# A change to a kernel

A Trainium2 kernel in raw Bass. Each change is traced through the code before it is run; then its result is given, and at the end why.

## The inputs

From the reference program:

~~~python
D_MODEL = 1024
BATCH = 1
SEQ = 256
DEPTH = 2
N_MEM = 256
EPS = 1e-6
A_WIDTH = 512
CONV_WIDTH = 3
POOL_WINDOWS = (2, 4, 8, 16)
POOL_GROUP = 128
B_WIDTH = 512
C_HEADS = 8
C_LATENT = 128
C_HEAD_DIM = 64
IDX_HEADS = 8
IDX_DIM = 64
DSA_TOPK_MAX = 256
Q_BLOCK = 128
REL_BUCKETS = 32
REL_MAX_DIST = 128
D_HEADS = 4
D_KEY = 128
D_VAL = 128
CHUNK = 64
X_HEADS = 4
X_HEAD_DIM = 256
N_KEYS = 128
N_EXPERTS = 16384
PEER_HEADS = 8
PEER_QDIM = 256
PEER_HALF = 128
PEER_TOPK = 16
PEER_BLOCK = 128
EVEN_SPLITS = (512, 512, 512, 512)
ODD_SPLITS = (1024, 128, 512, 64, 8, 512, 512, 512, 512)
EVEN_IN = 2048
ODD_IN = 3784
MIX_WIDTH = 1024
BLOCK = 128
MLA_HEADS = 8
MLA_Q_LORA = 256
MLA_KV_LORA = 128
MLA_NOPE = 64
MLA_ROPE = 32
MLA_V = 64
ROPE_BASE = 10000.0
DIL_HEADS = 8
DIL_HEAD_DIM = 64
DIL_PATTERNS = ((128, 1), (512, 4), (2048, 16))
SWA_Q_HEADS = 16
SWA_KV_HEADS = 2
SWA_HEAD_DIM = 64
SWA_WINDOW = 128
D_FF = -(-8 * D_MODEL // (3 * 256)) * 256
N_ODD = DEPTH // 2
def setup_inputs(seed=0):
    out = dict(first_inputs(seed))
    for name, value in second_inputs(seed + 1).items():
        if name != "x":
            out[name + "_2"] = value
    return out
def setup_inputs(seed=0):
    import zlib
    import numpy as np
    out = dict(_drawn_inputs(seed))
    spreads = {}
    factors = {'even_pool_scale': 2.901,
     'odd_kv_norm': 8.0,
     'odd_hg_norm': 6.684,
     'mem_norm': 5.988,
     'xattn_norm': 7.456,
     'peer_norm': 4.487,
     'e_q_norm_2': 7.498,
     'e_kv_norm_2': 4.002,
     'ffn_norm_2': 2.745,
     'o_sinks_2': 3.558}
    for name, (base, spread) in spreads.items():
        noise = np.random.default_rng([zlib.crc32(name.encode()), seed]).standard_normal(out[name].shape)
        drawn = base * np.exp(spread * noise) if base else spread * noise
        out[name] = __import__('jax').numpy.asarray(drawn.astype(out[name].dtype))
    for name, factor in factors.items():
        out[name] = (out[name] * factor).astype(out[name].dtype)
    return out
~~~

## The kernel

This version passes the check below. Parts that the changes do not touch are left out, as marked.

~~~python
from contextlib import ExitStack
import concourse.bass as bass
from concourse import mybir
import numpy as np
P = 128
T = 256
NT = T // P
D = 1024
DC = D // P
EPS = 1e-6
BLK = 1024
SLOTS = 2
NBUF = 4
BANKS = 4
ALL_BANKS = 8
# ... lines 16 to 18 left out
N_KEYS = 128
# ... lines 20 to 22 left out
D_FF = 2816
# ... lines 24 to 42 left out
NORMS = [("mix0", DC, "mix_norm", 0), ("mem", DC, "mem_norm", 0), ("x0", DC, "xattn_norm", 0),
# ... lines 44 to 47 left out
NORM_NO = {n[0]: i for i, n in enumerate(NORMS)}
ADDS = {"mix0": "even_out", "x0": "x0o", "peer0": None, "mix1": "odd_out", "x1": "x1o", "peer1": None,
        "mix2": "e_out", "ffn0": "ffn0d", "mix3": "o_out", "ffn1": "ffn1d"}
def attention_items(kind):
    heads = {"x0": 4, "x1": 4, "dsa": 8, "mla": 16, "swa": 16}[kind]
# ... lines 53 to 58 stand in the diff
        groups.append((key, reader))
    def lin(name, n, reader, per=1):
        for m in range(n):
# ... lines 62 to 97 left out
    def peer(l):
# ... lines 99 to 106 left out
                for f in range(2):
                    g((p + "s", tt, b, f), "act")
        if l == 0:
# ... lines 110 to 120 stand in the diff
        g(("even_in", m), "act")
        blocks.append((("even_in", m, 0), ("even_in", m)))
        if m == 7:
# ... lines 124 to 209 left out
def build_stacks(nc, x, mem, vecs, cst, w_stream, iw_w, sinks, rel_bias, c_cnt, c_neg, c_masks, c_bucket,
                 c_rope, c_dil, c_swa, out):
    groups, blocks = plan_groups()
    NO = {key: n for n, (key, _) in enumerate(groups)}
    BNO = {key: n for n, (key, _) in enumerate(blocks)}
    reader = ["dve" if r == "both" else r for _, r in groups]
    both_no = {key: n for n, key in enumerate(key for key, r in groups if r == "both")}
    assert len(NO) == len(groups) and len(BNO) == len(blocks)
    seen, rank = {"act": 0, "dve": 0}, []
    for r in reader:
        seen[r] += 1
# ... lines 221 to 228 stand in the diff
        turn = (turn + 1) % ALL_BANKS
    with ExitStack() as ctx:
        def sb(name, shape, dt=F32):
            return ctx.enter_context(nc.sbuf_tensor(name, shape, dt))
        def sem(name):
            return ctx.enter_context(nc.semaphore(name))
        def stage(*wanted):
            with ExitStack() as scope:
                held = [scope.enter_context(nc.sbuf_tensor(name, [P] + list(shape), dt)) for name, shape, dt in wanted]
                return [t[tuple([slice(None)] * (len(w[1]) + 1))] for t, w in zip(held, wanted)]
        AR = 32768 - DC * T
        h = stage(("h_before", [AR], F32), ("h", [DC, T], F32))[1]
        (gates,) = stage(("gates", [N_KEYS, T], F32))
# ... lines 242 to 278 left out
        hg_o = hg_A.rearrange("p (a b) -> p a b", a=4)
        ml_cq, ml_ckv, ml_kr, ml_qB, ml_kB, ml_vB, ml_nH, ml_nL, ml_q, ml_k, ml_vA, ml_rope, ml_t, ml_neg, \
            ml_dil, ml_nf = stage(
# ... lines 282 to 288 left out
                                          ("sw_bias", [32, 256], F32))
        ff_s, ff_f, ff_aH, ff_aL = stage(("ff_s", [2, 256], F32), ("ff_f", [2, 256], F32),
                                         ("ff_aH", [FC, 256], F32R), ("ff_aL", [FC, 256], F32R))
# ... lines 292 to 305 stand in the diff
        snk = sb("snk", [P, 16])
# ... lines 307 to 317 stand in the diff
        hn, memn, pr_q, wgt = (hnH, hnL), (memH, memL), (pr_qH, pr_qL), (wgtH, wgtL)
        ident, ones, iota = con[:, 0:128], con[:, 128:256], con[:, 256:384]
        def V(name, c):
            return vec[:, VOFF[name] + c:VOFF[name] + c + 1]
# ... lines 322 to 326 left out
        group_done = sem("group_done")
        read_by = {"act": sem("read_by_act"), "dve": sem("read_by_dve")}
        bank_high = sem("bank_high")
        slot_in = [sem(f"slot_in{i}") for i in range(SLOTS)]
        w_high, w_low = sem("w_high"), sem("w_low")
        v_done = sem("v_done")
        values, highs = sem("values"), sem("highs")
        sq_done, hn_done, h_ready = sem("sq_done"), sem("hn_done"), sem("h_ready")
        chain_v, chain_a = sem("chain_v"), sem("chain_a")
        x_in, mem_in, con_in, cst_in, cnt_in, odd_in_s, rb_in, ml_in, sw_in = [
            sem(n) for n in ("x_in", "mem_in", "tables_in", "small_weights_in", "cnt_in", "odd_consts_in", "relb_in", "mla_consts_in",
                             "swa_bias_in")]
        h_parked, h_back_in, kv_back_in = [sem(n) for n in ("h_parked", "h_back_in", "x1_kv_back_in")]
        kv_parked = [sem(f"x1_kv_parked{i}") for i in range(2)]
        zero_done, ev_y, pooled = sem("zero_done"), sem("ev_y"), sem("pooled")
# ... lines 342 to 347 stand in the diff
        ho_sq_s, silu_s, hg_y = sem("ho_squares"), sem("hg_silu"), sem("hg_y")
        ckv_sq_s, ckvn_s, rel_used = sem("ckv_sq"), sem("ckvn"), sem("rel_used")
        cq_sq_s, mla_n, mla_qk, ff_low = sem("cq_sq"), sem("mla_normed"), sem("mla_qk"), sem("ff_low")
        eps_set, sink_set = sem("eps_set"), sem("sink_set")
        out_done = sem("out_done")
        def freed_by(b):
# ... lines 354 to 375 stand in the diff
            return ring[:, b // 2 % SLOTS, b % 2 * BLK:(b % 2 + 1) * BLK]
        fed = {}
        def feed(eng, n):
            if id(eng) not in fed:
                return
            nxt, split, own = fed[id(eng)]
            while nxt < len(blocks) and (nxt < NBUF or last_read(nxt - NBUF) < n):
                if own(nxt):
                    split(eng, nxt)
                nxt += 1
            fed[id(eng)][0] = nxt
        def read_of(eng, key):
            n = NO[key]
            feed(eng, n)
            eng.wait_ge(read_by[reader[n]], rank[n])
# ... lines 391 to 395 left out
        for kind in ("x0", "dsa", "x1", "mla", "swa"):
# ... lines 397 to 413 left out
        def probs_done(eng, kind, j):
            if kind in ("x0", "x1"):
                read_of(eng, (kind, "S", j))
            else:
                feed(eng, NO[(kind, "S", j)])
# ... lines 419 to 425 stand in the diff
        block = ctx.enter_context(nc.Block())
        @block.sync
        def _(sp):
# ... lines 429 to 433 left out
            for p in range(SLOTS):
                sp.dma_start(ring[:, p, :], w_stream[p]).then_inc(slot_in[p], 16)
            with sp.Fori(1, npairs // SLOTS) as i:
                for slot in range(SLOTS):
                    sp.wait_ge(w_low, i * (2 * SLOTS) + (2 * slot + 2 - 2 * SLOTS))
                    sp.dma_start(ring[:, slot, :].unsqueeze(1), w_stream[bass.ds(i * SLOTS + slot, 1)].rearrange(
                        "a p n -> p a n")).then_inc(slot_in[slot], 16)
# ... lines 441 to 445 left out
        def _(pool):
            pool.dma_start(mem_raw, mem).then_inc(mem_in, 16)
            for dst, src in ((iww[:, :, :], iw_w), (snk[:, :], sinks),
# ... lines 449 to 455 stand in the diff
                pool.wait_ge(read_by["dve"], rank[NO[(f"x{l}o", DC - 1)]])
                pool.dma_start(h_dram[l], h).then_inc(h_parked, 16)
                fed[id(pool)] = [pools[l].start, split_low, lambda b: b in pools[l]]
                for m in range(8, 16):
                    feed(pool, NO[(f"peer{l}q", m)])
                if l == 0:
# ... lines 462 to 464 left out
                    for hh in range(2):
                        for tt in range(NT):
# ... lines 467 to 477 stand in the diff
            pool.dma_start(od_neg, c_neg).then_inc(odd_in_s, 16)
            pool.dma_start(hg_mask, c_masks).then_inc(odd_in_s, 16)
            pool.dma_start(hg_QL0.unsqueeze(1)[0:32, :, 0:512], c_bucket.unsqueeze(1)).then_inc(odd_in_s, 16)
# ... lines 481 to 491 left out
            for tt in range(NT):
                src = bass.AP(tensor=relb_dram.tensor, offset=T - 1 - tt * P, ap=[[8 * 512 - 1, P], [512, 8], [1, T]])
# ... lines 494 to 507 left out
        def _(pe):
            at = [0]
# ... lines 510 to 516 left out
            def reused(n):
                if before[n] is not None:
                    pe.wait_ge(read_by[reader[before[n]]], rank[before[n]])
# ... lines 520 to 525 left out
            def product(dst, left, right, start, stop):
                (lh, ll), (rh, rl) = left, right
                pe.matmul(dst, lh, rh, start=start, stop=False, skip_group_check=True)
                pe.matmul(dst, lh, rl, start=False, stop=False, skip_group_check=True)
                return pe.matmul(dst, ll, rh, start=False, stop=stop, skip_group_check=True)
            def both(pair, *ix):
                return pair[0][ix], pair[1][ix]
# ... lines 533 to 625 left out
            def peer(l):
                p = f"peer{l}"
                rms(p)
                for b in range(2):
                    lin(p + "q", range(8 * b, 8 * b + 8), hn, first=(lambda k: normed(p, k)) if b == 0 else None)
                    read_of(pe, (p + "q", 8 * b + 7))
                    for tt in range(NT):
                        for f in range(2):
                            ps = bank((p + "s", tt, b, f))
                            for j in range(4):
                                hp = 4 * f + j
                                last = product(ps[:, j * P:(j + 1) * P],
                                               both(pr_q, FULL, 8 * b + hp, slice(tt * P, (tt + 1) * P)),
                                               both(w((p + "key", b)), FULL, slice(hp * P, (hp + 1) * P)), True, True)
# ... lines 640 to 702 stand in the diff
                rms(f)
                for m in range(FC):
                    for s in range(2):
                        ps = bank((f + "gu", m, s))
                        blk = w((f + "gu", m, s))
# ... lines 708 to 712 left out
                        last.then_inc(group_done, 1)
# ... lines 714 to 815 left out
            for b in range(4):
                for e in range(2):
                    for s in range(2):
                        ps = bank(("uq", 2 * b + e, s))
                        blk = w(("uq", b))
# ... lines 821 to 856 left out
        def _(act):
            links, reads, splits = [0], [0], [0]
            fed[id(act)] = [0, split_high, lambda b: True]
            def link(ins):
                links[0] += 1
                ins.then_inc(chain_a, 1)
                act.wait_ge(chain_a, links[0])
            def take(key):
                assert reader[NO[key]] == "act" and rank[NO[key]] == reads[0] + 1, key
                reads[0] += 1
# ... lines 867 to 873 stand in the diff
                    read_of(act, key)
                else:
                    splits[0] += 1
                    act.wait_ge(values, splits[0])
                act.activation(dst, src, ACT.Copy).then_inc(highs, 1)
            def high_of(key, dst, scale=1.0, src=lambda ps: ps[:, 0:T]):
                ps = filled(act, key)
                act.activation(dst, src(ps), ACT.Copy, scale=scale).then_inc(bank_high, 1)
            def squares(name):
                i = NORM_NO[name]
                src = mem_raw if name == "mem" else h
# ... lines 885 to 905 left out
            def attention(kind):
# ... lines 907 to 937 left out
                for tt in range(NT):
                    for half in range(2):
                        high_of((kind, "OT", tt, half), att_OTH[:, half * 4:half * 4 + 4, tt * P:(tt + 1) * P],
                                src=lambda ps: ps[:, :].rearrange("p (a b) -> p a b", a=4))
# ... lines 942 to 955 left out
            def peer(l):
# ... lines 957 to 965 left out
                if l == 0:
# ... lines 967 to 970 left out
                    for hh in range(2):
                        for tt in range(NT):
# ... lines 973 to 1023 stand in the diff
                squares(f)
                for m in range(FC):
# ... lines 1026 to 1028 left out
                    act.activation(ff_s[:, m % 2, :], ps[:, 0:T], ACT.Silu).then_inc(read_by["act"], 1)
# ... lines 1030 to 1032 left out
            act.wait_ge(eps_set, 1)
# ... lines 1034 to 1037 left out
            for m in range(16):
                dst = ev_pv[:, m, 16:272] if m < 4 else (ev_u, ev_c, ev_b)[(m - 4) % 3][:, (m - 4) // 3, :]
# ... lines 1040 to 1132 left out
        def _(dve):
            links, reads, splits = [0], [0], [0]
            fed[id(dve)] = [0, split_low, lambda b: not any(b in r for r in pools)]
            def link(ins):
                links[0] += 1
                ins.then_inc(chain_v, 1)
                dve.wait_ge(chain_v, links[0])
            def take(key):
                assert reader[NO[key]] == "dve" and rank[NO[key]] == reads[0] + 1, key
                reads[0] += 1
# ... lines 1143 to 1149 stand in the diff
                return dve.tensor_tensor(dst, src, part.bitcast(F32), ALU.subtract)
            def low_of(key, dst, part, src=lambda ps: ps[:, 0:T]):
                ps = take(key)
                dve.wait_ge(bank_high, both_no[key] + 1)
                dve.tensor_tensor(dst, src(ps), part.bitcast(F32), ALU.subtract).then_inc(read_by["dve"], 1)
            def rms(name):
                _, _, gain, col = NORMS[NORM_NO[name]]
                src = mem_raw if name == "mem" else h
                dst = h if name == "final" else sq
                H, L = (memH, memL) if name == "mem" else hn
                whole = name in ("final", "final2")
# ... lines 1161 to 1167 stand in the diff
            def add(name):
                for m in range(DC):
                    ps = take((ADDS[name], m))
                    dve.tensor_tensor(h[:, m, :], h[:, m, :], ps[:, 0:T], ALU.add).then_inc(read_by["dve"], 1)
            def attention(kind):
# ... lines 1173 to 1213 left out
                for tt in range(NT):
                    for half in range(2):
                        place = (FULL, slice(half * 4, half * 4 + 4), slice(tt * P, (tt + 1) * P))
                        low_of((kind, "OT", tt, half), att_OTL[place], att_OTH[place],
                               src=lambda ps: ps[:, :].rearrange("p (a b) -> p a b", a=4))
            def peer(l):
# ... lines 1220 to 1272 left out
                for tt in range(NT):
                    dve.wait_ge(exps, NT * l + tt + 1)
                    link(dve.tensor_reduce(small[:, 32:40], pr_e[tt], AX.X, ALU.add))
                    link(dve.reciprocal(small[:, 40:48], small[:, 32:40]))
                    dve.tensor_tensor(pr_g[tt], pr_e[tt], spread(small[:, 40:48], 2, KTOP),
# ... lines 1278 to 1322 stand in the diff
                for c in range(DC):
                    dve.tensor_tensor(h[:, c, :], h_back[:, c, :], psacc[c // 2][:, (c % 2) * T:(c % 2 + 1) * T],
# ... lines 1325 to 1373 left out
            for j in range(4):
# ... lines 1375 to 1381 left out
                dve.tensor_tensor(ycat[:, j, :], ev_b[:, j, :], ev_z[:, j, :], ALU.mult).then_inc(values, 1)
            for j in range(4):
                low(ycatL[:, j, :], ycat[:, j, :], ycatH[:, j, :]).then_inc(ev_y, 1)
            for j in range(4):
                ps = take(("pool", j))
                dve.wait_ge(bank_high, both_no[("pool", j)] + 1)
                dve.scalar_tensor_tensor(ycatL[:, 4 + j, :], ps[:, 0:T], V("even_pool_scale", j),
                                         ycatH[:, 4 + j, :].bitcast(F32), ALU.mult,
                                         ALU.subtract).then_inc(read_by["dve"], 1)
            add("mix0")
            cross(0)
# ... lines 1393 to 1399 stand in the diff
                dve.tensor_scalar(od_iw[:, tt, :], ps[:, 0:8], 8 ** -0.5, None, ALU.mult).then_inc(read_by["dve"], 1)
            dve.wait_ge(odd_in_s, 48)
            dve.wait_ge(hg_sig, 1)
# ... lines 1403 to 1408 left out
            for tt in range(NT):
                for hd in range(8):
                    i = tt * 8 + hd
                    read_of(dve, ("is", tt, hd))
                    if hd == 0:
                        dve.tensor_scalar(od_sc[:, tt, :], od_rel[:, i % 2, :], od_iw[:, tt, 0:1], None,
                                          ALU.mult).then_inc(rel_used, 1)
# ... lines 1416 to 1461 left out
            dve.tensor_tensor(dk, A3[:, :, 0, P - 1:P].broadcast_to([P, 4, P]), A3[:, :, 0, :],
                              ALU.subtract).then_inc(hg_diff, 1)
# ... lines 1464 to 1469 left out
            dve.tensor_tensor(KX, dk, k3[:, :, 0, :], ALU.mult).then_inc(hg_prod, 1)
            keep_level(n - 1, LEVELS[-1])
            link(dve.tensor_scalar(od_sel, od_sc, -3.2e38, None, ALU.is_lt))
            link(dve.tensor_scalar(od_sel, od_sel, -1.0, -NEG, ALU.add, ALU.mult))
            link(dve.tensor_tensor(od_sel, od_sel, od_neg, ALU.add))
# ... lines 1475 to 1481 stand in the diff
            dve.wait_ge(rb_in, 32)
            attention("dsa")
# ... lines 1484 to 1493 left out
            dve.tensor_tensor(ml_t[r, 0, :], ml_kr[r, 0, :], ml_rope[r, 0, :], ALU.mult)
            link(dve.tensor_tensor(ml_t[r, 1, :], ml_kr[r, 1, :], ml_rope[r, 1, :], ALU.mult))
# ... lines 1496 to 1505 stand in the diff
            r = slice(0, 96)
            for hd in range(8):
                for s in range(2):
                    ps = take(("uq", hd, s))
                    dve.tensor_tensor(ml_t[r, s, :], ps[r, 0:T], ml_rope[r, s, :], ALU.mult).then_inc(read_by["dve"], 1)
                dve.wait_ge(read_by["dve"], reads[0])
# ... lines 1512 to 1524 left out
def _tables():
    f = np.float32
    tok = np.arange(T)
# ... lines 1528 to 1541 left out
    onehot = (np.arange(32)[:, None] == bucket[None, :]).astype(f)
# ... lines 1543 to 1578 left out
    groups, blocks = plan_groups()
    out = np.zeros((len(blocks), P, BLK), np.float32)
    for n, (key, _) in enumerate(blocks):
# ... lines 1582 to 1588 left out
        elif name in ("x0k", "x1k"):
            b = chunk(a["xattn_wkv"][int(name[1])], m)
        elif name in ("x0v", "x1v"):
            wv = a["xattn_wkv"][int(name[1])][:, D + m * 512:D + (m + 1) * 512]
            b = cut(wv[key[2] * 256:(key[2] + 1) * 256], slice(None))
        elif name in ("x0q", "x1q"):
            b = chunk(a["xattn_wq"][int(name[1])], m)
        elif name in ("x0o", "x1o"):
            b = chunk(a["xattn_wo"][int(name[1])], m)
        elif name in ("peer0q", "peer1q"):
            b = chunk(a["peer_wq"][int(name[4])], m)
        elif name in ("peer0key", "peer1key"):
            keys = a["peer_keys"][int(name[4])].reshape(16, P, P)[8 * m:8 * m + 8]
            b = keys.transpose(2, 0, 1).reshape(P, -1)
        elif name in ("peer0u", "peer1u"):
            u = a["peer_u"][int(name[4])][m * P:(m + 1) * P]
            b = u.reshape(P, DC, P).transpose(2, 1, 0).reshape(P, -1)
        elif name in ("peer0v", "peer1v"):
# ... lines 1607 to 1637 left out
        elif name in ("ffn0gu", "ffn1gu"):
            b = chunk(a["f_w_gate_up_2"][int(name[3])], key[2] * FC + m)
        elif name in ("ffn0d", "ffn1d"):
# ... lines 1641 to 1683 left out
~~~

## The check

Each version is built for the chip and then run in the instruction-level simulator with its race detector on. The run must end, and the outputs must be finite and agree with the reference within bounds. A version can fail by a data race, a semaphore race, a deadlock, NaN or inf, wrong values, a read of memory that it has not written, or a refusal by the build. The simulator fills memory that was never written with NaN and refuses most reads of bytes that still belong to an earlier tile.

## Change 1, to the kernel above

~~~diff
--- before.py
+++ after.py
@@ -53,6 +53,8 @@
     return [(h, tt) for h in range(heads) for tt in range(NT)]
 ATT_LAG_PT, ATT_LAG_O = 2, 5
 DEEP = 4
+AHEAD = 40
+POOLED = AHEAD + 3
 def plan_groups():
     groups, blocks = [], []
     def g(key, reader):
@@ -110,11 +112,9 @@
             keys_values(1)
         for tt in range(NT):
             g((p + "slotT", tt), "act")
-        for q in range(T // 4):
-            g((p + "G", q), "act")
         for n in range(N_KEYS):
-            g((p + "U", n), "act")
-            blocks.append(((p + "u", n), (p + "U", n)))
+            blocks.append(((p + "u", n), ("act", l, n)))
+        for n in range(N_KEYS):
             blocks.append(((p + "v", n), ("peer", l, n)))
     norm("mix0")
     for m in range(16):
@@ -221,8 +221,8 @@
         rank.append(seen[r])
     bank_of, before, holder, turn = [], [], {}, 0
     for n, (key, _) in enumerate(groups):
-        looped = key[0] in ("peer0G", "peer0U", "peer1G", "peer1U")
-        turn = key[1] % BANKS if looped else 0 if groups[n - 1][0][0] in ("peer0U", "peer1U") else turn
+        slots = ("peer0slotT", "peer1slotT")
+        turn = BANKS + key[1] if key[0] in slots else 0 if groups[n - 1][0][0] in slots else turn
         bank_of.append(turn)
         before.append(holder.get(turn))
         holder[turn] = n
@@ -292,14 +292,13 @@
         sb("arena", [P, 32768])
         (sq,) = stage(("sq", [DC, T], F32))
         (onehot,) = stage(("onehot", [16, P], F32))
-        gact, wf, wgtH, wgtL = stage(("gact", [2, T], F32), ("wf", [2, T], F32), ("wgtH", [2, T], F32R),
-                                     ("wgtL", [2, T], F32R))
+        act_in, wgtH, wgtL = stage(("act_in", [4, T], F32), ("wgtH", [2, T], F32R), ("wgtL", [2, T], F32R))
         sb("shared", [P, DC * T])
         hnH, hnL = sb("hnH", [P, DC, T], F32R), sb("hnL", [P, DC, T], F32R)
         ring = sb("ring", [P, SLOTS, 2 * BLK])
         wH, wL = sb("wH", [P, NBUF, BLK], F32R), sb("wL", [P, NBUF, BLK], F32R)
-        root_sb = sb("root", [P, T])
-        eps = sb("eps", [P, 1])
+        act_out = sb("act_out", [P, 2, T])
+        root_sb = act_out[:, 0, :]
         vec = sb("vec", [P, NVEC])
         con = sb("con", [P, NCST])
         iww = sb("iww", [P, DC, 8])
@@ -307,11 +306,13 @@
         rb = sb("rb", [32, 8])
         slotT = sb("slotT", [P, 3, T])
         small = sb("small", [P, 96])
+        eps = small[:, 80:81]
         lbv = sb("lbv", [P, 24])
         psum = [ctx.enter_context(nc.psum_tensor(f"bank{i}", [P, 512], F32)) for i in range(ALL_BANKS)]
         psacc = psum[BANKS:]
         relb_dram = nc.dram_tensor("relb_rows", [P, 8, 512], F32, kind="Internal").ap()
         h_dram = nc.dram_tensor("h_parked", [2, P, DC, T], F32, kind="Internal").ap()
+        act_dram = nc.dram_tensor("act_parked", [N_KEYS, P, T], F32, kind="Internal").ap()
         x1k_dram = nc.dram_tensor("x1k_parked", [P, 8, T], F32, kind="Internal").ap()
         x1v_dram = nc.dram_tensor("x1v_parked", [P, 2, 1024], F32, kind="Internal").ap()
         FULL = slice(None)
@@ -342,6 +343,9 @@
         att_logits, att_probs = sem("att_logits"), sem("att_probs")
         tops, exps, picks = sem("tops"), sem("exps"), sem("picks")
         onehots, weighted, wgt_high, wgt_low = [sem(n) for n in ("onehots", "weighted", "wgt_high", "wgt_low")]
+        u_done, u_read, g_done, g_read = [sem(n) for n in ("u_done", "u_read", "g_done", "g_read")]
+        act_parked = [sem(f"act_parked{i}") for i in range(2)]
+        act_back = [sem(f"act_back{i}") for i in range(4)]
         rows_out = sem("relb_rows_out")
         lb_max, lb_exp = sem("lb_max"), sem("lb_exp")
         hg_sig, hg_ln, hg_diff, hg_exp, hg_prod = [sem(n) for n in ("hg_sig", "hg_ln", "hg_diff", "hg_exp", "hg_prod")]
@@ -354,22 +358,25 @@
             return blocks[b][1]
         def last_read(b):
             key = freed_by(b)
-            return NO[(f"peer{key[1]}U", min(key[2] + 1, N_KEYS - 1))] if key[0] == "peer" else NO[key]
-        def split_high(eng, b, i=None):
-            eng.wait_ge(slot_in[b // 2 % SLOTS], 16 * (b // 4 + 1) if i is None else i * 32 + 16 * (b // 4 + 1))
+            if key[0] == "act":
+                return len(groups)
+            return NO[(f"peer{key[1]}slotT", NT - 1)] if key[0] == "peer" else NO[key]
+        def split_high(eng, b, i=0):
+            eng.wait_ge(slot_in[b // 2 % SLOTS], i * 16 + 16 * (b // 4 + 1))
             if b >= NBUF:
-                key = freed_by(b - NBUF if i is None else b - NBUF + 8)
-                back = 0 if i is None else i * 4 - 4
-                if key[0] == "peer":
-                    eng.wait_ge(v_done, back + (key[1] * N_KEYS + key[2] + 1))
+                key = freed_by(b - NBUF)
+                if key[0] == "act":
+                    eng.wait_ge(u_done, i * 4 + (key[1] * N_KEYS + key[2] + 1))
+                elif key[0] == "peer":
+                    eng.wait_ge(v_done, i * 4 + (key[1] * N_KEYS + key[2] + 1))
                 else:
-                    eng.wait_ge(group_done, back + (NO[key] + 1))
+                    eng.wait_ge(group_done, NO[key] + 1)
             eng.activation(wH[:, b % NBUF, :], raw(b), ACT.Copy).then_inc(w_high, 1)
-        pools = [range(BNO[(f"peer{l}q", 8, 0)], BNO[(f"peer{l}u", 0)] + NBUF) for l in range(2)]
-        def split_low(eng, b, i=None):
-            if i is None and any(b in (r.start, r.stop) for r in pools):
+        pools = [range(BNO[(f"peer{l}q", 8, 0)], BNO[(f"peer{l}u", 0)] + POOLED) for l in range(2)]
+        def split_low(eng, b, i=0):
+            if isinstance(i, int) and any(b in (r.start, r.stop) for r in pools):
                 eng.wait_ge(w_low, b)
-            eng.wait_ge(w_high, b + 1 if i is None else i * 8 + (b + 1))
+            eng.wait_ge(w_high, i * 4 + (b + 1))
             eng.tensor_tensor(wL[:, b % NBUF, :], raw(b), wH[:, b % NBUF, :].bitcast(F32),
                               ALU.subtract).then_inc(w_low, 1)
         def raw(b):
@@ -419,7 +426,7 @@
                 eng.wait_ge(att_probs, probs_base[kind] + j + 1)
         def added(eng, name, c=DC - 1):
             if name in ("peer0", "peer1"):
-                feed(eng, NO[(name + "U", N_KEYS - 1)] + 1)
+                feed(eng, NO[(name + "slotT", NT - 1)] + 1)
                 eng.wait_ge(h_ready, DC * int(name[4]) + c + 1)
             else:
                 read_of(eng, (ADDS[name], c))
@@ -449,7 +456,7 @@
                              (rb[:, :], rel_bias)):
                 pool.dma_start(dst, src).then_inc(cst_in, 16)
             pool.dma_start(ev_cnt, c_cnt).then_inc(cnt_in, 16)
-            pool.memset(eps[:, :], EPS).then_inc(eps_set, 1)
+            pool.memset(eps, EPS).then_inc(eps_set, 1)
             pool.memset(ev_pv[:, :, 0:16], 0.0).then_inc(zero_done, 1)
             pool.memset(ev_cu[:, :, 0:2], 0.0).then_inc(zero_done, 1)
             def park(l):
@@ -467,11 +474,14 @@
                             read_of(pool, ("x1v", hh, tt))
                             pool.dma_start(x1v_dram[:, tt, hh * 512:(hh + 1) * 512],
                                            x1_v[:, tt, :]).then_inc(kv_parked[tt], 16)
-                feed(pool, NO[(f"peer{l}U", 0)])
-                assert fed[id(pool)][0] == pools[l].stop
+                feed(pool, NO[(f"peer{l}slotT", 0)])
+                b0 = BNO[(f"peer{l}u", 0)]
+                assert fed[id(pool)][0] == b0 + NBUF
                 del fed[id(pool)]
+                for b in range(b0 + NBUF, pools[l].stop):
+                    split_low(pool, b)
                 pool.wait_ge(h_parked, 16 * (l + 1))
-                pool.wait_ge(weighted, l * N_KEYS + DC)
+                pool.wait_ge(wgt_low, l * N_KEYS + DC)
                 pool.dma_start(h_back, h_dram[l]).then_inc(h_back_in, 16)
             park(0)
             added(pool, "peer0")
@@ -640,63 +650,69 @@
                             last.then_inc(group_done, 1)
                 if l == 0:
                     keys_values(1)
+                n0, b0 = NO[(p + "slotT", 0)], BNO[(p + "u", 0)]
+                assert at[0] == n0
+                held = [max(n for n in range(n0) if bank_of[n] == b) for b in range(ALL_BANKS)]
+                def evacuated(b):
+                    pe.wait_ge(read_by[reader[held[b]]], rank[held[b]])
+                def acts(i, c):
+                    if isinstance(i, int) and 4 * i + c < BANKS:
+                        evacuated(c)
+                    else:
+                        pe.wait_ge(u_read, i * 4 + (l * N_KEYS + c + 1 - BANKS))
+                    pe.wait_ge(w_low, i * 4 + (b0 + c + 1))
+                    blk = both((wH, wL), FULL, (b0 + c) % NBUF)
+                    for k in range(DC):
+                        last = product(psum[c % BANKS][:, 0:T], both(blk, FULL, slice(k * P, (k + 1) * P)),
+                                       both(hn, FULL, k), k == 0, k == DC - 1)
+                    last.then_inc(u_done, 1)
+                def tokens(i, j):
+                    if not isinstance(i, int):
+                        pe.wait_ge(g_read, i * 4 + (l * T // 4 + j + 1 - BANKS))
+                    elif j >= NT:
+                        evacuated(BANKS + j)
+                    pe.wait_ge(onehots, i * 4 + (l * T // 4 + j + 1))
+                    for m in range(4):
+                        k = (4 * j + m) % 8
+                        last = pe.matmul(psacc[j][:, m * P:(m + 1) * P], onehot[:, k, :], onehot[:, 8 + k, :],
+                                         start=True, stop=True)
+                    last.then_inc(g_done, 1)
+                def outs(i, c):
+                    pe.wait_ge(wgt_low, i * 4 + (l * N_KEYS + c + 1))
+                    pe.wait_ge(w_low, i * 4 + (b0 + N_KEYS + c + 1))
+                    blk = both((wH, wL), FULL, (b0 + N_KEYS + c) % NBUF)
+                    for m in range(DC):
+                        last = product(psacc[m // 2][:, (m % 2) * T:(m % 2 + 1) * T],
+                                       both(blk, FULL, slice(m * P, (m + 1) * P)), both(wgt, FULL, c % 2),
+                                       isinstance(i, int) and (i, c) == (0, 0) and m % 2 == 0, False)
+                    last.then_inc(v_done, 1)
+                for j in range(4):
+                    acts(0, j)
+                with pe.Fori(1, AHEAD // 4) as i:
+                    for j in range(4):
+                        acts(i, j)
                 for tt in range(NT):
                     ps = bank((p + "slotT", tt))
                     pe.wait_ge(picks, NT * l + tt + 1)
                     for k, src in enumerate((pr_g[tt], pr_i1[tt], pr_i2[tt])):
                         last = pe.transpose(ps[:, k * P:(k + 1) * P], src.rearrange("p a b -> p (a b)"), ident)
                     last.then_inc(group_done, 1)
-                n0 = NO[(p + "G", 0)]
-                assert at[0] == n0
-                def tokens(i):
-                    for b in range(BANKS):
-                        n = n0 + b
-                        if isinstance(i, int):
-                            reused(n)
-                        else:
-                            pe.wait_ge(read_by["act"], i * BANKS + (rank[n0] + b - BANKS))
-                        pe.wait_ge(onehots, i * BANKS + (l * T // 4 + b + 1))
-                        for j in range(4):
-                            k = (4 * b + j) % 8
-                            last = pe.matmul(psum[bank_of[n]][:, j * P:(j + 1) * P], onehot[:, k, :],
-                                             onehot[:, 8 + k, :], start=True, stop=True)
-                        last.then_inc(group_done, 1)
-                tokens(0)
+                for j in range(4):
+                    acts(0, AHEAD + j)
+                    tokens(0, j)
                 with pe.Fori(1, T // 16) as i:
-                    tokens(i)
-                at[0] += T // 4
-                u0, b0 = NO[(p + "U", 0)], BNO[(p + "u", 0)]
-                def first(i, j):
-                    n = u0 + j
-                    if isinstance(i, int):
-                        reused(n)
-                    else:
-                        pe.wait_ge(read_by["act"], i * 4 + (rank[u0] + j - BANKS))
-                    pe.wait_ge(w_low, i * 8 + (b0 + 2 * j + 1))
-                    blk = both((wH, wL), FULL, (b0 + 2 * j) % NBUF)
-                    for k in range(DC):
-                        last = product(psum[bank_of[n]][:, 0:T], both(blk, FULL, slice(k * P, (k + 1) * P)),
-                                       both(hn, FULL, k), k == 0, k == DC - 1)
-                    last.then_inc(group_done, 1)
-                def second(i, j):
-                    pe.wait_ge(wgt_low, i * 4 + (l * N_KEYS + j + 1))
-                    pe.wait_ge(w_low, i * 8 + (b0 + 2 * j + 2))
-                    blk = both((wH, wL), FULL, (b0 + 2 * j + 1) % NBUF)
-                    for c in range(DC):
-                        last = product(psacc[c // 2][:, (c % 2) * T:(c % 2 + 1) * T],
-                                       both(blk, FULL, slice(c * P, (c + 1) * P)), both(wgt, FULL, j % 2),
-                                       isinstance(i, int) and (i, j) == (0, 0) and c % 2 == 0, False)
-                    last.then_inc(v_done, 1)
-                first(0, 0)
-                for j in range(1, 4):
-                    first(0, j)
-                    second(0, j - 1)
+                    for j in range(4):
+                        acts(i, AHEAD + j)
+                        tokens(i, j)
+                with pe.Fori(0, (N_KEYS - AHEAD - T // 4) // 4) as i:
+                    for j in range(4):
+                        acts(i, AHEAD + T // 4 + j)
+                pe.wait_ge(g_read, (l + 1) * T // 4)
+                for j in range(4):
+                    outs(0, j)
                 with pe.Fori(1, N_KEYS // 4) as i:
                     for j in range(4):
-                        first(i, j)
-                        second(i, j - 1)
-                second(N_KEYS // 4 - 1, 3)
-                at[0] += N_KEYS
+                        outs(i, j)
                 stands[0] = b0 + 2 * N_KEYS
             def ffn(l):
                 f = f"ffn{l}"
@@ -867,7 +883,7 @@
                 return filled(act, key)
             def root(key, n):
                 ps = take(key)
-                act.activation(root_sb[:, :], ps[:, 0:T], ACT.Sqrt, bias=eps[:, :],
+                act.activation(root_sb, ps[:, 0:T], ACT.Sqrt, bias=eps,
                                scale=1.0 / n).then_inc(read_by["act"], 1)
             def high(dst, src, key=None):
                 if key:
@@ -973,51 +989,71 @@
                             if hh:
                                 act.wait_ge(kv_parked[tt], 16 * 5)
                             copy(("x1v", hh, tt), x1_v[:, tt, :], cols=512)
+                feed(act, NO[(p + "slotT", 0)])
+                b0 = BNO[(p + "u", 0)]
+                assert fed[id(act)][0] == b0 + NBUF
+                def acted(i, c):
+                    act.wait_ge(u_done, i * 4 + (l * N_KEYS + c + 1))
+                    if l or not isinstance(i, int) or 4 * i + c >= 2:
+                        act.wait_ge(act_parked[c % 2], i * 32 + 16 * (l * N_KEYS // 2 + c // 2))
+                    act.activation(act_out[:, c % 2, :], psum[c % BANKS][:, 0:T],
+                                   ACT.Gelu_apprx_tanh).then_inc(u_read, 1)
+                    split_high(act, b0 + NBUF + c, i)
+                    act.wait_ge(u_read, i * 4 + (l * N_KEYS + c + 1))
+                    act.dma_start(act_dram[bass.ds(i * 4 + c, 1)].rearrange("a p t -> p a t"),
+                                  act_out[:, c % 2, :].unsqueeze(1)).then_inc(act_parked[c % 2], 16)
+                def gated(i, j):
+                    act.wait_ge(g_done, i * 4 + (l * T // 4 + j + 1))
+                    act.activation(gates[:, :, bass.ds(i * 16 + 4 * j, 4)],
+                                   psacc[j][:, :].rearrange("p (t n) -> p n t", t=4), ACT.Copy).then_inc(g_read, 1)
+                def acts_back(i, c):
+                    act.wait_ge(act_parked[c % 2], i * 32 + 16 * (l * N_KEYS // 2 + c // 2 + 1))
+                    act.dma_start(act_in[:, c % 4, :].unsqueeze(1), act_dram[bass.ds(i * 4 + c, 1)].rearrange(
+                        "a p t -> p a t")).then_inc(act_back[c % 4], 16)
+                def weights_high(i, c):
+                    act.wait_ge(weighted, i * 4 + (l * N_KEYS + c + 1))
+                    if not isinstance(i, int) or 4 * i + c >= 2:
+                        act.wait_ge(v_done, i * 4 + (l * N_KEYS + c - 1))
+                    act.activation(wgtH[:, c % 2, :].unsqueeze(1), gates[:, bass.ds(i * 4 + c, 1), :],
+                                   ACT.Copy).then_inc(wgt_high, 1)
+                with act.Fori(0, AHEAD // 4 - 1) as i:
+                    for j in range(4):
+                        acted(i, j)
                 for tt in range(NT):
                     act.wait_ge(tops, NT * l + tt + 1)
                     act.activation(pr_e[tt], pr_e[tt], ACT.Exp).then_inc(exps, 1)
+                for j in range(4):
+                    acted(0, AHEAD - 4 + j)
                 for tt in range(NT):
                     ps = take((p + "slotT", tt))
                     act.activation(slotT[:, :, tt * P:(tt + 1) * P], ps[:, 0:3 * P].rearrange("p (a b) -> p a b", a=3),
                                    ACT.Copy).then_inc(read_by["act"], 1)
-                n0 = NO[(p + "G", 0)]
                 act.wait_ge(h_parked, 16 * (l + 1))
                 for buf in kv_parked:
                     act.wait_ge(buf, 16 * 6)
                 with act.Fori(0, T // 16) as i:
-                    for b in range(BANKS):
-                        act.wait_ge(group_done, i * BANKS + (n0 + b + 1))
-                        act.activation(gates[:, :, bass.ds(i * 16 + 4 * b, 4)],
-                                       psum[bank_of[n0 + b]][:, :].rearrange("p (t n) -> p n t", t=4),
-                                       ACT.Copy).then_inc(read_by["act"], 1)
-                reads[0] += T // 4
-                u0, b0 = NO[(p + "U", 0)], BNO[(p + "u", 0)]
-                feed(act, u0)
-                assert fed[id(act)][0] == b0 + 4
-                def row(i, j, v, u):
-                    at = i * 4
-                    act.wait_ge(group_done, at + (u0 + j + 1))
-                    if not isinstance(i, int) or at + j >= 2:
-                        act.wait_ge(weighted, at + (l * N_KEYS + j - 1))
-                    act.activation(gact[:, j % 2, :], psum[bank_of[u0 + j]][:, 0:T],
-                                   ACT.Gelu_apprx_tanh).then_inc(read_by["act"], 1)
-                    act.wait_ge(weighted, at + (l * N_KEYS + j + 1))
-                    if not isinstance(i, int) or at + j >= 2:
-                        act.wait_ge(v_done, at + (l * N_KEYS + j - 1))
-                    act.activation(wgtH[:, j % 2, :], wf[:, j % 2, :], ACT.Copy).then_inc(wgt_high, 1)
-                    for b, wanted in ((b0 + 2 * j + 3, v), (b0 + 2 * j + 4, u)):
-                        if wanted and isinstance(i, int):
-                            split_high(act, b + 8 * i)
-                        elif wanted:
-                            split_high(act, b, i)
+                    for j in range(4):
+                        acted(i, AHEAD + j)
+                        gated(i, j)
                 for j in range(4):
-                    row(0, j, j >= 1, True)
-                with act.Fori(1, N_KEYS // 4 - 1) as i:
+                    acts_back(0, j)
+                with act.Fori(0, (N_KEYS - AHEAD - T // 4) // 4) as i:
                     for j in range(4):
-                        row(i, j, True, True)
+                        acted(i, AHEAD + T // 4 + j)
                 for j in range(4):
-                    row(N_KEYS // 4 - 1, j, j < 3, j < 2)
-                reads[0] += N_KEYS
+                    weights_high(0, j)
+                    acts_back(1, j)
+                    if j:
+                        split_high(act, b0 + N_KEYS + 3 + j)
+                with act.Fori(0, N_KEYS // 4 - 2) as i:
+                    for j in range(4):
+                        weights_high(i, 4 + j)
+                        acts_back(i, 8 + j)
+                        split_high(act, b0 + N_KEYS + 7 + j, i)
+                for j in range(4):
+                    weights_high(N_KEYS // 4 - 1, j)
+                    if not j:
+                        split_high(act, b0 + 2 * N_KEYS - 1)
                 fed[id(act)][0] = b0 + 2 * N_KEYS
             def ffn(l):
                 f = f"ffn{l}"
@@ -1143,7 +1179,7 @@
                 return filled(dve, key)
             def root(key):
                 read_of(dve, key)
-                link(dve.reciprocal(root_sb[:, :], root_sb[:, :]))
+                link(dve.reciprocal(root_sb, root_sb))
             def low(dst, src, part):
                 splits[0] += 1
                 dve.wait_ge(highs, splits[0])
@@ -1161,7 +1197,7 @@
                 root(("norm", name))
                 for c in range(DC + 1):
                     if c < DC:
-                        dve.scalar_tensor_tensor(dst[:, c, :], src[:, c, :], V(gain, col + c), root_sb[:, :],
+                        dve.scalar_tensor_tensor(dst[:, c, :], src[:, c, :], V(gain, col + c), root_sb,
                                                  ALU.mult, ALU.mult).then_inc(hn_done if whole else values, 1)
                     if c and not whole:
                         low(L[:, c - 1, :], sq[:, c - 1, :], H[:, c - 1, :]).then_inc(hn_done, 1)
@@ -1278,45 +1314,52 @@
                                       ALU.mult).then_inc(picks, 1)
                     dve.wait_ge(picks, NT * l + tt + 1)
                 read_of(dve, (p + "slotT", 1))
-                n0 = NO[(p + "G", 0)]
-                def rows(i):
-                    for b in range(4):
-                        if not isinstance(i, int) or b >= 2:
-                            dve.wait_ge(group_done, i * 4 + (n0 + b - 1))
-                        for j in range(4):
-                            k = (4 * b + j) % 8
-                            tok = i * 16 + (4 * b + j)
-                            dve.tensor_scalar(onehot[:, k, :], iota, slotT[:, 2, bass.ds(tok, 1)], None, ALU.is_equal)
-                            last = dve.tensor_scalar(onehot[:, 8 + k, :], iota, slotT[:, 1, bass.ds(tok, 1)],
-                                                     slotT[:, 0, bass.ds(tok, 1)], ALU.is_equal, ALU.mult)
-                        last.then_inc(onehots, 1)
-                rows(0)
+                b0 = BNO[(p + "u", 0)]
+                def rows(i, j):
+                    if not isinstance(i, int) or j >= 2:
+                        dve.wait_ge(g_done, i * 4 + (l * T // 4 + j - 1))
+                    for m in range(4):
+                        k = (4 * j + m) % 8
+                        tok = i * 16 + (4 * j + m)
+                        dve.tensor_scalar(onehot[:, k, :], iota, slotT[:, 2, bass.ds(tok, 1)], None, ALU.is_equal)
+                        last = dve.tensor_scalar(onehot[:, 8 + k, :], iota, slotT[:, 1, bass.ds(tok, 1)],
+                                                 slotT[:, 0, bass.ds(tok, 1)], ALU.is_equal, ALU.mult)
+                    last.then_inc(onehots, 1)
+                def weigh(i, c):
+                    dve.wait_ge(act_back[c % 4], i * 16 + 16 * (l * N_KEYS // 4 + c // 4 + 1))
+                    row = gates[:, bass.ds(i * 4 + c, 1), :]
+                    dve.tensor_tensor(row, act_in[:, c % 4, :].unsqueeze(1), row, ALU.mult).then_inc(weighted, 1)
+                def weights_low(i, c):
+                    dve.wait_ge(wgt_high, i * 4 + (l * N_KEYS + c + 1))
+                    dve.tensor_tensor(wgtL[:, c % 2, :].unsqueeze(1), gates[:, bass.ds(i * 4 + c, 1), :],
+                                      wgtH[:, c % 2, :].bitcast(F32).unsqueeze(1), ALU.subtract).then_inc(wgt_low, 1)
+                for j in range(4):
+                    rows(0, j)
+                    split_low(dve, b0 + POOLED + j)
                 with dve.Fori(1, T // 16) as i:
-                    rows(i)
-                u0, b0 = NO[(p + "U", 0)], BNO[(p + "u", 0)]
-                feed(dve, u0)
-                assert fed[id(dve)][0] == b0 + 4
-                def row(i, j, v, u):
-                    dve.wait_ge(read_by["act"], i * 4 + (rank[u0] + j))
-                    row_no = i * 4 + j
-                    dve.tensor_tensor(wf[:, j % 2, :].unsqueeze(1), gact[:, j % 2, :].unsqueeze(1),
-                                      gates[:, bass.ds(row_no, 1), :], ALU.mult).then_inc(weighted, 1)
-                    dve.wait_ge(wgt_high, i * 4 + (l * N_KEYS + j + 1))
-                    dve.tensor_tensor(wgtL[:, j % 2, :], wf[:, j % 2, :], wgtH[:, j % 2, :].bitcast(F32),
-                                      ALU.subtract).then_inc(wgt_low, 1)
-                    for b, wanted in ((b0 + 2 * j + 3, v), (b0 + 2 * j + 4, u)):
-                        if wanted and isinstance(i, int):
-                            split_low(dve, b + 8 * i)
-                        elif wanted:
-                            split_low(dve, b, i)
-                dve.wait_ge(w_low, b0 + NBUF)
+                    for j in range(4):
+                        rows(i, j)
+                        split_low(dve, b0 + POOLED + j, i)
+                with dve.Fori(0, (N_KEYS - AHEAD - T // 4) // 4) as i:
+                    for j in range(4):
+                        split_low(dve, b0 + POOLED + T // 4 + j, i)
+                dve.wait_ge(g_read, (l + 1) * T // 4)
+                weigh(0, 0)
                 for j in range(4):
-                    row(0, j, j >= 1, True)
+                    weigh(0, j + 1)
+                    weights_low(0, j)
+                    split_low(dve, b0 + N_KEYS + 3 + j)
                 with dve.Fori(1, N_KEYS // 4 - 1) as i:
                     for j in range(4):
-                        row(i, j, True, True)
+                        weigh(i, j + 1)
+                        weights_low(i, j)
+                        split_low(dve, b0 + N_KEYS + 3 + j, i)
                 for j in range(4):
-                    row(N_KEYS // 4 - 1, j, j < 3, j < 2)
+                    if j < 3:
+                        weigh(N_KEYS // 4 - 1, j + 1)
+                    weights_low(N_KEYS // 4 - 1, j)
+                    if not j:
+                        split_low(dve, b0 + 2 * N_KEYS - 1)
                 fed[id(dve)][0] = b0 + 2 * N_KEYS
                 dve.wait_ge(v_done, (l + 1) * N_KEYS)
                 dve.wait_ge(h_back_in, 16 * (l + 1))
@@ -1393,7 +1436,7 @@
             peer(0)
             rms("mix1")
             root(("ckv_sq",))
-            dve.scalar_tensor_tensor(od_ckvn, od_ckv, V("odd_kv_norm", 0), root_sb[:, :], ALU.mult,
+            dve.scalar_tensor_tensor(od_ckvn, od_ckv, V("odd_kv_norm", 0), root_sb, ALU.mult,
                                      ALU.mult).then_inc(ckvn_s, 1)
             for tt in range(NT):
                 ps = take(("iw", tt))
@@ -1475,7 +1518,7 @@
             dve.wait_ge(silu_s, 1)
             for hd in range(4):
                 root(("ho_sq", hd))
-                link(dve.scalar_tensor_tensor(hg_o[:, hd, :], hg_o[:, hd, :], V("odd_hg_norm", hd), root_sb[:, :],
+                link(dve.scalar_tensor_tensor(hg_o[:, hd, :], hg_o[:, hd, :], V("odd_hg_norm", hd), root_sb,
                                               ALU.mult, ALU.mult))
                 dve.tensor_tensor(hg_o[:, hd, :], hg_o[:, hd, :], od_hg[:, hd, :], ALU.mult).then_inc(values, 1)
                 low(od_yL[:, 4 + hd, :], hg_o[:, hd, :], od_yH[:, 4 + hd, :]).then_inc(hg_y, 1)
@@ -1496,10 +1539,10 @@
             link(dve.tensor_tensor(ml_k[r, :, :], spread(ml_t[r, 0, :], 1, 8), spread(ml_t[r, 1, :], 1, 8), ALU.add))
             root(("cq_sq",))
             for c in range(2):
-                dve.scalar_tensor_tensor(ml_nf[:, c, :], ml_cq[:, c, :], V("e_q_norm_2", c), root_sb[:, :],
+                dve.scalar_tensor_tensor(ml_nf[:, c, :], ml_cq[:, c, :], V("e_q_norm_2", c), root_sb,
                                          ALU.mult, ALU.mult).then_inc(values, 1)
             root(("ckv2_sq",))
-            dve.scalar_tensor_tensor(ml_nf[:, 2, :], ml_ckv, V("e_kv_norm_2", 0), root_sb[:, :], ALU.mult,
+            dve.scalar_tensor_tensor(ml_nf[:, 2, :], ml_ckv, V("e_kv_norm_2", 0), root_sb, ALU.mult,
                                      ALU.mult).then_inc(values, 1)
             for c in range(3):
                 low(ml_nL[:, c, :], ml_nf[:, c, :], ml_nH[:, c, :]).then_inc(mla_n, 1)
~~~

### Trace

1. The hunks, in order.
- Constants `AHEAD = 40`, `POOLED = 43`.
- `plan_groups`: groups G and U leave; blocks become 128 u, then 128 v.
- `bank_of`: slotT takes banks 4 and 5, the next group bank 0.
- Buffers: `act_in`, `act_out`; `root_sb` becomes `act_out[:, 0, :]`, `eps` becomes `small[:, 80:81]`; DRAM `act_dram` is added.
- Semaphores: `u_done`, `u_read`, `g_done`, `g_read`, `act_parked` (2), `act_back` (4).
- `last_read`, `split_high`, `pools`, `split_low`: steps of 4 blocks per trip.
- `added`: feeds to slotT. `park`: pool splits 39 further blocks; `h_back` waits on `wgt_low`.
- PE, ACT and DVE peer bodies are rewritten. The remaining hunks rename `root_sb`.

2. Are all weight blocks split once and in order? ACT: `feed` stops at b0+4, because `last_read` of an act block is `len(groups)`. `acted(c)` splits b0+4+c, so c = 0..127 gives b0+4..b0+131. Next come 132..134 (`if j`), 135+4i+j for i = 0..29 giving 135..254, then 255. Low parts: pool takes b0+4..b0+42. DVE takes 43..46, 47..106 (i = 1..15), 107..130 (six trips), 131..134, 135..254 (i = 1..30), 255. All 256 are covered without overlap. At the handoff `b in (r.start, r.stop)` holds for b0+43, with i = 0 an int, so DVE waits `w_low >= b`. The counts of `w_low` stay unambiguous.

3. Is wH overwritten early? b0+4+c waits `u_done >= l*128+c+1`, which PE raises with the last matmul of c. Block b0+132 waits `v_done >= l*128+1`, and b0+135+j waits 4+j. wL follows through `w_high`. The ring slot wait moves by 16 per four blocks, which is one pair per slot. This closes.

4. PSUM. `acts(0, c)` for c < 4 waits for the last holder of banks 0..3; later trips wait `u_read >= l*128+c-3`. For c = 40 that is l*128+37, so bank 0's c = 36 has been read. slotT goes through `bank`, on banks 4 and 5. `tokens(0, 0)` and `tokens(0, 1)` lack `evacuated`, but they wait on `onehots`, and DVE writes those only after `read_of(dve, (p + "slotT", 1))`, hence after ACT's reads. Banks 6 and 7 use `evacuated`. Later tokens wait `g_read` four back. `outs` begins after `g_read >= (l+1)*64`. Its first matmul in each bank starts, and the second half finds its bits clear and overwrites; the Trainium skill's PSUM page states that rule. The next group in bank 0 depends on `h_ready`, after all of these reads.

5. Does the early phase deadlock? ACT runs c = 0..35, then waits `tops`, which needs DVE alone. PE runs c = 0..39 before waiting `picks`; c = 39 needs block b0+39 split by pool, whose high half comes from `acted(35)`, before ACT's wait on `tops`. PE's c = 36..39 need `u_read` for 32..35. ACT then gives `exps`, DVE gives `picks`, and PE transposes. Pool's b0+42 needs `acted(38)`, after `exps`; nothing earlier waits for it. This closes.

6. The interleaved phase, quad q: rows q waits tokens q-2. DVE's split of 43+q waits `acted(39+q)`. PE's acts(39+q) needs the split made at quad q-4, and tokens q-2 needs rows q-2. Every edge points to earlier work. At q = 0, split 43 waits acted(39), already reached; at q = 2, split 45 waits acted(41), which follows gated(0) and tokens(0). At the last quad, 63, split 106 waits acted(102). No cycle forms.

7. The output phase. DVE: weigh 0, then weigh c+1, low c, split. Weigh 4 needs `act_back[0] >= 16*(l*32+2)`, issued after weights_high(0). ACT's split 135+j waits `v_done` 4+j; outs(3+j) needs `wgt_low` 4+j and block b0+131+j, both already issued. Last trip: split 255 waits `v_done` 124, and outs(123) needs block 251, split in the loop's last trip. Weighs cover 0, 1..4, 5..124, 125..127.

8. `act_out` and `act_dram`: can a DMA still read a half being overwritten? `acted(c)` waits `act_parked[c%2] >= 16*(l*64 + c//2)`, every earlier store of that parity; c = 2 waits 16, and c = 103 waits 16*51 for l = 0. Only one store per semaphore is in flight, which answers the Trainium skill's DMA warning about two sharing one. The store itself waits `u_read >= l*128+c+1`, so the Gelu has landed. `acts_back` waits one store further. Layer 1's overwrite follows ACT's wait for all 128 `weighted`.

9. Aliases. `sq`, `onehot` and `act_in`/`wgtH`/`wgtL` are three stages of 8 KiB at one place. Could `acts_back(0, j)` overwrite live onehots? ACT's last `gated` waited `g_done >= l*64+64`, so PE has read them all. `act_in[c%4]` is refilled after `weighted >= c-3`. `root_sb` shares with `act_out[:, 0, :]`: the first `acted` follows PE's use of hn, hence DVE's reads; the next root follows the waits for all stores.

10. `gates` is now multiplied in place. ACT reads row c after `weighted`; DVE reads it after `wgt_high`, which also orders its own write. wgt halves wait `v_done >= c-1`. `h_back` waits `wgt_low >= l*128+8`, so both readers have finished the first eight rows; the old wait had the same eight-row extent.

11. Does `feed` after the peer work? `added` uses NO[slotT 1]+1, above `last_read` of v blocks, so four next blocks are split, each behind `v_done`. Pool's entry is deleted and returns at once.

12. Is column 80 of `small` free? Printed uses are 32:40 and 40:48; lines that may use others are left out. Its writer is `pool.memset(eps, EPS)` under `eps_set`.

13. Space: growth is 1 KiB less the old `eps`. The visible large tensors reach 204,800 bytes; with `act_out` 2,048, `slotT` 3,072, `small` 384 and `lbv` 96 this is 210,400. `con`'s three visible parts (1,536), `iww` (256), `snk` (64) and `rb` (32) make 212,288 of about 212,992. `vec` and any remainder of `con` have unseen sizes, so the total cannot be formed; it is narrow.

14. Forecast: no printed line shows a failure. The riskiest access is the `act_in` load over the onehots, closed by `gated`'s `g_done` wait. The remaining risks are the narrow space and the unseen columns of `small`. A pass is expected.

Verdict before the run: it passes the check (chance of passing: 80 in 100).

### Result

The version passed the check.

## Why change 1 passed

A near version deadlocked:

~~~text
DeadlockException: Deadlock detected!
simulate(): machine quiescent with 7 timeline(s) still parked — deadlock:
  Core 0: DVE waits for ACT, ACT waits for PE, PE waits for DVE.
  The program has branches, so an instruction said to be still to come may never run.
  Core 0: DVE is stuck at I-17722 (TensorTensor, kernel.py:380): w_high (Sem106) is 226 and must be >= 227. ACT I-13562 (Activation, kernel.py:374) would add 1, but ACT is stuck at it; 293 more instructions would add to it.
[cut]
~~~

From that version to this one:

~~~diff
--- before.py
+++ after.py
@@ -1046,9 +1046,9 @@
                     if j:
                         split_high(act, b0 + N_KEYS + 3 + j)
-                with act.Fori(1, N_KEYS // 4 - 1) as i:
+                with act.Fori(0, N_KEYS // 4 - 2) as i:
                     for j in range(4):
-                        weights_high(i, j)
-                        acts_back(i, 4 + j)
-                        split_high(act, b0 + N_KEYS + 3 + j, i)
+                        weights_high(i, 4 + j)
+                        acts_back(i, 8 + j)
+                        split_high(act, b0 + N_KEYS + 7 + j, i)
                 for j in range(4):
                     weights_high(N_KEYS // 4 - 1, j)
~~~

The code decides this. `split_high` calls `freed_by(b - NBUF)` once while the loop body is built, so that first block fixes which semaphore every trip waits on; `i` only adds `i * 4`.

In this version the output loop passes `b0 + N_KEYS + 7 + j` from trip 0. The freed block is b0+131+j, v block 3+j, a "peer" key. The wait is `v_done` >= i*4 + l*128 + 4 + j: 4 at the first trip, 123 at the last (i = 29, j = 3) for l = 0. `outs` reaches each.

The near version passed `b0 + N_KEYS + 3 + j` with trips from 1. The rows, blocks, DMA counts and `slot_in` values are the same. But at j = 0 the freed block is b0+127, the last u block, an "act" key. Trip 1 then waits `u_done` >= 4 + 128 = 132 in layer 0, while PE raises it only to 128 before the output phase ends.

The message fits. DVE sits at a TensorTensor needing `w_high` 227, and ACT at the Activation that would raise it. That is the `split_low`/`split_high` pair of b0+135. ACT is said to wait for PE, and PE raises `u_done`. The cut text does not name ACT's semaphore, so that part is likely.

On a chip. No chip run of this version is shown, and a pass in the simulator leaves that open.

The trace in hindsight. The forecast was right. Step 3 decided it with "b0+135+j waits 4+j", and step 7 carried it on: outs(3+j) meets that count, and split 255 meets 124. Both recount correctly. The trace did not say that the semaphore is chosen once per loop from the trip-0 block, which is the point the near version broke. Steps 4 (`bank`'s own wait), 10 (where `h_back` lies) and 12 (other columns of `small`) rested partly on left-out lines. The pass settles the two open doubts for this build and simulator: the narrow space of step 13, and column 80 of `small`.

To carry over. When a helper picks its semaphore at build time from a block number and the loop variable only adds to the count, check that the block passed for trip 0 is of the same kind as the block of every trip, and that each wait's value is one its semaphore can reach.
